# A change to a kernel

A Trainium2 kernel in Tile. Each change is traced through the code before it is run; then its result is given, and at the end why.

## The inputs

From the reference program:

~~~python
D_MODEL = 1024
BATCH = 1
SEQ = 512
DEPTH = 2
CTX_LEN = 256
GRID_W = 64
HEAD_DIM = 64
FOURIER_W = 256
FOURIER_GROUPS = 4
ATTN_HEADS = 6
ATTN_KV_HEADS = 2
ATTN_GROUP = ATTN_HEADS // ATTN_KV_HEADS
ATTN_W = ATTN_HEADS * HEAD_DIM
KV_W = ATTN_KV_HEADS * HEAD_DIM
RWKV_HEADS = 6
RWKV_W = RWKV_HEADS * HEAD_DIM
MIX_W = FOURIER_W + ATTN_W + RWKV_W
WINDOW = 128
BLOCK = 128
ROPE_BASE = 10000.0
DECAY_LORA = 64
ICLR_LORA = 64
GATE_LORA = 128
CONV_W = 3
FFN_DIM = 2752
N_MOD = 9
NORM_EPS = 1e-6
GN_EPS = 64e-5
IN_WIDTHS = (FOURIER_W, ATTN_W, KV_W, KV_W, RWKV_W, RWKV_W, RWKV_W, DECAY_LORA, DECAY_LORA, ICLR_LORA, ICLR_LORA, GATE_LORA)
IN_W = FOURIER_W + ATTN_W + 2 * KV_W + 3 * RWKV_W + 2 * DECAY_LORA + 2 * ICLR_LORA + GATE_LORA
kernel_name = 'hybrid_fourier_swa_rwkv7_prefix_dit'
_drawn_inputs = setup_inputs
def setup_inputs(seed: int = 0) -> dict:
    key = jax.random.key(seed)
    ks = jax.random.split(key, 32)
    L, D, F = DEPTH, D_MODEL, FFN_DIM
    f32 = jnp.float32
    def nrm(i, shape, scale):
        return jax.random.normal(ks[i], shape, f32) * scale
    return {
        'x': nrm(0, (BATCH, SEQ, D), 1.0),
        'c': nrm(1, (BATCH, D), 1.0),
        'ctx': nrm(2, (BATCH, CTX_LEN, D), 1.0),
        'c_ctx': nrm(3, (D,), 1.0),
        'mod_w': nrm(4, (L, D, N_MOD * D), 0.5 * D ** -0.5),
        'mod_b': nrm(5, (L, N_MOD * D), 0.02),
        'norm_g': 1.0 + nrm(6, (L, 6, D), 0.05),
        'ffn1_wi': nrm(7, (L, D, 2 * F), D ** -0.5),
        'ffn1_wo': nrm(8, (L, F, D), F ** -0.5),
        'mix_w_in': nrm(9, (L, D, IN_W), D ** -0.5),
        'mix_w_out': nrm(10, (L, MIX_W, D), MIX_W ** -0.5),
        'attn_sink': nrm(11, (L, ATTN_HEADS), 0.5),
        'rwkv_conv': nrm(12, (L, CONV_W, 3 * RWKV_W), 0.2).at[:, CONV_W // 2].add(1.0),
        'rwkv_w0': jax.random.uniform(ks[13], (L, 2, RWKV_W), f32, -6.0, 1.0),
        'rwkv_w2': nrm(14, (L, 2, DECAY_LORA, RWKV_W), 0.1),
        'rwkv_a0': nrm(15, (L, 2, RWKV_W), 0.5),
        'rwkv_a2': nrm(16, (L, 2, ICLR_LORA, RWKV_W), 0.5 * ICLR_LORA ** -0.5),
        'rwkv_g2': nrm(17, (L, GATE_LORA, RWKV_W), GATE_LORA ** -0.5),
        'rwkv_k_k': 0.85 + nrm(18, (L, RWKV_W), 0.05),
        'rwkv_k_a': 1.0 + nrm(19, (L, RWKV_W), 0.05),
        'rwkv_r_k': nrm(20, (L, RWKV_HEADS, HEAD_DIM), 0.1),
        'rwkv_ln_g': 1.0 + nrm(21, (L, RWKV_W), 0.05),
        'rwkv_ln_b': nrm(22, (L, RWKV_W), 0.02),
        'ffn2_wi': nrm(23, (L, D, 2 * F), D ** -0.5),
        'ffn2_wo': nrm(24, (L, F, D), F ** -0.5),
    }
def setup_inputs(seed=0):
    import zlib
    import numpy as np
    out = dict(_drawn_inputs(seed))
    spreads = {}
    factors = {'attn_sink': 64.0,
     'rwkv_w2': 4.426,
     'rwkv_k_k': 15.117,
     'rwkv_k_a': 3.852,
     'rwkv_ln_g': 13.609,
     'rwkv_ln_b': 33.991}
    for name, (base, spread) in spreads.items():
        noise = np.random.default_rng([zlib.crc32(name.encode()), seed]).standard_normal(out[name].shape)
        drawn = base * np.exp(spread * noise) if base else spread * noise
        out[name] = jnp.asarray(drawn.astype(out[name].dtype))
    for name, factor in factors.items():
        out[name] = (out[name] * factor).astype(out[name].dtype)
    return out
~~~

## The kernel

This version passes the check below. Parts that the changes do not touch are left out, as marked.

~~~python
from contextlib import ExitStack
import numpy as np
import concourse.bass as bass
import concourse.tile as tile
from concourse import mybir
F32 = mybir.dt.float32
F32R = mybir.dt.float32r
BF = mybir.dt.bfloat16
AF = mybir.ActivationFunctionType
OP = mybir.AluOpType
AX = mybir.AxisListType
PS = bass.MemoryType.PSUM
DR = bass.MemoryType.DRAM
D, S, CL, DEPTH, FFN = 1024, 512, 256, 2, 2752
NT = S + CL
FT = [(i, min(128, FFN - i)) for i in range(0, FFN, 128)]
LAT = [("l", i) for i in range(4)]
CTX = [("c", i) for i in range(2)]
def r32(ap):
    return ap.bitcast(F32)
class Net:
    def __init__(self, ctx, tc, a, out):
        self.ctx, self.tc, self.nc, self.a, self.out = ctx, tc, tc.nc, a, out
        nc = self.nc
        P = lambda n, **k: ctx.enter_context(self.pool(n, **k))
# ... lines 26 to 28 left out
        self.dp = P("dram", bufs=1, space=DR)
        self.dma = nc.sync.dma_start
        cp = self.cp
        self.ident = self.const("ident", [128, 128])
        self.eps = cp.tile([128, 1], F32, name="eps")
# ... lines 34 to 40 left out
    marks = None
    def mark(self, label):
        if self.marks is not None:
            self.marks.append((label, self.nc.next_id()))
    def pool(self, name, bufs=1, **k):
        if k.get("space") != DR:
            k["reuse_waits"] = "tile"
        return self.tc.tile_pool(name=name, bufs=bufs, **k)
    def const(self, name, shape, key=None):
        t = self.cp.tile(shape, F32, name=name)
        self.dma(t, self.a[key or name])
        return t
    def layer_params(self, l):
        nc, a = self.nc, self.a
        st = self.xp.tile([128, 128], F32, name="prow", tag="prow", bufs=2)
# ... lines 56 to 62 left out
        ps = self.pst.tile([128, 512], F32, name="pm", tag="m")
        nc.tensor.transpose(ps[:, :128], st, self.ident)
        pc = self.cp.tile([128, 96], F32, name=f"pcol", bufs=2)
        nc.vector.tensor_copy(pc, ps[:, :96])
        return pc
    def cond(self):
        nc = self.nc
        rows = self.xp.tile([16, 128], F32, name="crow", tag="prow", bufs=2)
        self.dma(rows[0:8], self.a["c"][0].rearrange("(k p) -> k p", p=128))
        self.dma(rows[8:16], self.a["c_ctx"].rearrange("(k p) -> k p", p=128))
        sl = self.xp.tile([16, 128], F32, name="crow2", tag="prow", bufs=2)
        nc.scalar.activation(sl, rows, AF.Silu)
        ps = self.pst.tile([128, 512], F32, name="pm", tag="m")
        nc.tensor.transpose(ps[:, :16], sl, self.ident[:16, :16])
        cT = self.cp.tile([128, 16], F32, name="cT")
        nc.vector.tensor_copy(cT, ps[:, :16])
        self.cT = cT
        self.cTz = self.cp.tile([128, 8, 32], F32, name="cTz")
# ... lines 81 to 84 left out
    def mod_tiles(self, l):
        if l not in self.md:
            self.md[l] = [self.dp.tile([2, D], F32, name=f"md{l}_{m}") for m in range(9)]
            self.mcol[l] = self.cp.tile([128, 2, 9, 8], F32, name="mcol", bufs=2)
    def mod_steps(self, l, m, wp, pf):
        nc = self.nc
        self.mod_tiles(l)
        steps = []
        for h in range(2):
            cs = slice(m * D + h * 512, m * D + (h + 1) * 512)
            st = {}
            def part(q, cs=cs, st=st):
                self.mark('mod')
                w = wp.tile([128, 4, 512], F32, name="wmod", bufs=2)
                self.dma(w, self.a["mod_w"][l, q * 512:(q + 1) * 512, cs].rearrange("(k p) c -> p k c", p=128))
                if q == 0:
                    st["ps"] = pf([128, 512])
                for g in range(4):
                    r = slice(32 * g, 32 * g + 32)
                    nc.tensor.matmul(st["ps"][r], lhsT=self.cTz[:, 4 * q + g], rhs=w[:, g], start=(q == 0), stop=(q == 1),
                                     tile_position=(0, 32 * g))
            def total(h=h, cs=cs, st=st):
                self.mark('modt')
                acc = wp.tile([128, 512], F32, name="macc", bufs=1)
                nc.scalar.copy(acc, st["ps"])
                self.dma(acc[2:3], self.a["mod_b"][l:l + 1, cs])
                ps = pf([128, 512])
                if m in (2, 5, 8):
                    nc.tensor.matmul(ps[0:2], lhsT=self.sel4, rhs=acc, start=True, stop=True)
                    row = wp.tile([2, 512], F32, name="mrow", bufs=1)
                    nc.scalar.copy(row, ps[0:2])
                    self.dma(self.md[l][m][:, h * 512:(h + 1) * 512], row)
                else:
                    for s in range(4):
                        nc.tensor.matmul(ps[:, 2 * s:2 * s + 2], lhsT=acc[:, s * 128:(s + 1) * 128], rhs=self.sel4, start=True, stop=True)
                    nc.scalar.copy(self.mcol[l][:, :, m, 4 * h:4 * h + 4], ps[:, :8].rearrange("p (s t) -> p t s", t=2))
            steps += [lambda part=part: part(0), lambda part=part: part(1), total]
        return steps
    def mod(self, l, ms, stg):
        nc = self.nc
        self.mod_tiles(l)
        ps = self.pst.tile([128, 512], F32, name="pmod", tag="m")
        nch = 2 * len(ms)
        br = self.xp.tile([128, 512], F32, name="brow", tag="xn")
# ... lines 129 to 132 left out
        for kt in range(8):
            ts = []
            for m in ms:
                t = stg.tile([128, D], F32, name="stg", tag="stg")
# ... lines 137 to 142 left out
        mr = self.xp.tile([128, 512], F32, name="mrow", tag="mrow", bufs=1)
# ... lines 144 to 149 left out
        pt = self.pst.tile([128, 4, 128], F32, name="pmT", tag="m")
# ... lines 151 to 156 left out
    def norm_cols(self, l, n, m_shift, m_scale):
        nc = self.nc
        pc, mc = self.pcol[l], self.mcol[l]
        A = self.sp.tile([128, 2, 8], F32, name="acol", tag="acol", bufs=2)
        g = pc[:, n * 8:(n + 1) * 8]
        for s in range(2):
            nc.vector.scalar_tensor_tensor(A[:, s], mc[:, s, m_scale], 1.0, g, op0=OP.add, op1=OP.mult)
        return {"l": (A[:, 0], mc[:, 0, m_shift]), "c": (A[:, 1], mc[:, 1, m_shift])}
    def gate_row(self, l, n, m, s, half):
        nc = self.nc
        t = self.xp.tile([128, D], F32, name="grow" + s, tag="grow" + s, bufs=1)
        src = self.md[l][m][(0 if s == "l" else 1), :]
        self.dma(t, bass.AP(tensor=src.tensor, offset=src.offset, ap=[[0, 128], [1, D]]))
        gb = self.xp.tile([128, D], F32, name="xn", tag="xn")
        src = self.a["norm_g"][l, n]
        self.dma(gb, bass.AP(tensor=src.tensor, offset=src.offset, ap=[[0, 128], [1, D]]))
        nc.vector.scalar_tensor_tensor(t, t, half, gb, op0=OP.mult, op1=OP.mult)
        return t
    def rstd(self, x):
        nc = self.nc
        junk = self.xp.tile([128, D], BF, name="junk", tag="junk", bufs=1)
        ss = self.sp.tile([128, 1], F32, name="ss")
        nc.scalar.activation(junk, x, AF.Square, accum_out=ss)
        sd = self.sp.tile([128, 1], F32, name="sd")
        nc.scalar.activation(sd, ss, AF.Sqrt, bias=self.eps, scale=1.0 / D)
        rs = self.sp.tile([128, 1], F32, name="rs")
        nc.vector.reciprocal(rs, sd)
        return rs
    def new_h(self):
        self.hT = {}
        for s, n in (("l", S), ("c", CL)):
            for p in ("h", "o"):
                self.hT[s, p] = self.hp.tile([128, 8, n], F32R, name=f"h{s}{p}", tag=f"h{s}{p}")
        self.xn = {}
    def prenorm(self, t, x, cols):
# ... lines 192 to 194 left out
        xn = self.xp.tile([128, D], F32, name="xn", tag="xn")
# ... lines 196 to 199 left out
        A, B = cols[s]
        pair = [self.xn[s, i - 1], xn]
        n0 = (i - 1) * 128
        for k2 in range(4):
            ps = self.pst.tile([128, 2, 256], F32, name="ptr", tag="b")
# ... lines 205 to 208 left out
            for k in range(2):
                kt = 2 * k2 + k
                f = self.xp.tile([128, 256], F32, name="hf", tag="hf", bufs=2)
# ... lines 212 to 215 left out
    def load_x(self, t):
        x = self.xp.tile([128, D], F32, name="xt", tag="xt")
        self.dma(x, self.xsrc[t])
        return x
    def start_norm(self, toks, cols):
        self.new_h()
        for t in toks:
            self.prenorm(t, self.load_x(t), cols)
    def residual(self, t, o, grow, name):
        nc = self.nc
        rs = self.rstd(o)
        x = self.load_x(t)
        nc.vector.scalar_tensor_tensor(o, o, rs, grow, op0=OP.mult, op1=OP.mult)
        nc.vector.tensor_add(x, x, o)
        return x
    def keep_x(self, t, x, name):
        d = self.dp.tile([128, D], F32, name=f"{name}_{t[0]}{t[1]}")
        self.dma(d, x)
        self.xsrc[t] = d
    def split_w(self, src, shape, w=None):
        nc = self.nc
        p = shape[0]
        t = self.rp.tile([128] + shape[1:], F32, name="stg", tag="stg", bufs=self.ring[0])
        self.dma(t[:p], src)
        h = self.rp.tile([128] + shape[1:], F32R, name="wh", tag="wh", bufs=self.ring[1])
        o = self.rp.tile([128] + shape[1:], F32R, name="wo", tag="wo", bufs=self.ring[1])
        nc.scalar.copy(h[:p], t[:p])
        nc.vector.tensor_sub(o[:p], t[:p], r32(h[:p]))
        return h, o
    def ffn(self, l, wi, wo, toks, post, mods=()):
# ... lines 246 to 249 left out
        wo = wo[l]
        mods = list(mods)
        with self.pool("ffn", bufs=1) as fp, self.pool("ring", side="right") as rp:
            self.rp, self.ring = rp, (3, 6)
            acc = {t: fp.tile([128, D], F32, name=f"acc{t[0]}{t[1]}") for t in toks}
            hT = self.hT
            chunks = [FT[i:i + 4] for i in range(0, len(FT), 4)]
            for ci, ch in enumerate(chunks):
                g = []
                for c0, w in ch:
                    gw = self.split_w(wi[:, :, c0:c0 + w], [128, 8, w])
                    uw = self.split_w(wi[:, :, FFN + c0:FFN + c0 + w], [128, 8, w])
                    pg = self.pst.tile([128, 512], F32, name="pg", tag="a")
                    pu = self.pst.tile([128, 512], F32, name="pu", tag="a")
                    def prod(ps, ww, s):
                        n = 0
                        for kt in range(8):
                            for wp, hp in ((0, "h"), (0, "o"), (1, "h")):
                                nc.tensor.matmul(ps[:w], lhsT=ww[wp][:, kt, :w], rhs=hT[s, hp][:, kt, :],
                                                 start=(n == 0), stop=(n == 23))
                                n += 1
                    prod(pg, gw, "l")
                    prod(pu, uw, "l")
                    sg = fp.tile([128, NT], F32, name="sg", bufs=2)
# ... lines 274 to 276 left out
                    if ctxs:
                        n = NT
                        pc = self.pst.tile([128, 2, CL], F32, name="pc", tag="c")
# ... lines 280 to 283 left out
                    gh = fp.tile([128, NT], F32R, name="gh", bufs=4)
                    go = fp.tile([128, NT], F32R, name="go", bufs=4)
# ... lines 286 to 291 left out
                for t in toks:
                    t0 = t[1] * 128 + (S if t[0] == "c" else 0)
                    for hf in range(2):
                        cs = slice(hf * 512, hf * 512 + 512)
                        ps = self.pst.tile([128, 512], F32, name="po", tag="b")
# ... lines 297 to 308 left out
    def mixer(self, l, need_ctx):
        nc, tc, a = self.nc, self.tc, self.a
        self.l = l
        self.need_ctx = need_ctx
        win = a["mix_w_in"][l].rearrange("(k p) c -> p k c", p=128)
        hT = self.hT
        with self.pool("mixo", bufs=1) as mo:
            self.mo = mo
            self.sink = mo.tile([128, 2, 6], F32, name="sink")
# ... lines 318 to 320 left out
            w2t = [mo.tile([102, 384], F32, name=f"w2t{z}") for z in range(2)]
# ... lines 322 to 326 left out
            a2t = mo.tile([128, 384], F32, name="a2t")
            self.dma(a2t, a["rwkv_a2"][l].rearrange("z r c -> (z r) c"))
            g2t = mo.tile([128, 384], F32, name="g2t")
            self.dma(g2t, a["rwkv_g2"][l])
            oka = mo.tile([128, 3], F32, name="oka")
            pc = self.pcol[l]
            nc.vector.tensor_scalar(oka, pc[:, 84:87], -0.5, 1.0, op0=OP.mult, op1=OP.add)
            sel = mo.tile([128, 3, 6], F32, name="sel")
            self.dma(sel, a["sel"])
            tw = [mo.tile([(102, 65)[z], NT], F32, name=f"tw{z}") for z in range(2)]
            for z in range(2):
                nc.gpsimd.memset(tw[z][64:65], 1.0)
            za = mo.tile([128, NT], F32, name="za")
            self.zgd = self.dp.tile([128, NT], F32, name=f"zgd{l}")
            self.mixd = [self.dp.tile([128, NT], F32, name=f"mixd{l}_{i}") for i in range(8)]
            self.rw = dict(w2t=w2t, a2t=a2t, g2t=g2t, oka=oka, tw=tw, za=za, sel=sel)
            bones = mo.tile([128, 128], F32, name="bones")
            self.dma(bones, a["bones"])
            self.rkd = self.dp.tile([128, 6, NT], F32, name=f"rkd{l}")
            self.bvd = self.dp.tile([128, 3, NT], F32, name=f"bvd{l}")
            self.vtd = self.dp.tile([2, 64, 12, 3, 64], F32, name=f"vtd{l}")
            self.qd = self.dp.tile([128, 3, NT], F32, name=f"qd{l}")
            wm = mo.tile([128, 2, 128], F32, name="wm")
            self.dma(wm, a["wmask"])
            kf = mo.tile([128, NT], F32, name="kf")
            vt = mo.tile([128, 6, 128], F32, name="vt")
            self.att = (wm, kf, vt)
            with self.pool("ring", side="right") as rp, self.pool("psi", bufs=1, space=PS) as pi:
                self.rp, self.ring = rp, (3, 3)
                self.at = lambda shape, name="at": pi.tile(shape, F32, name=name, tag="at", bufs=5)
                def proj(c0, ctxs=True, lat=True):
                    pieces = c0 if isinstance(c0, list) else [(c0, 128)]
                    t = rp.tile([128, 8, 128], F32, name="stg", tag="stg", bufs=3)
# ... lines 360 to 363 left out
                    h = rp.tile([128, 8, 128], F32R, name="wh", tag="wh", bufs=3)
                    lo = rp.tile([128, 8, 128], F32R, name="wo", tag="wo", bufs=3)
# ... lines 366 to 368 left out
                    for s, n in (("l", S), ("c", CL)):
# ... lines 370 to 372 left out
                        ps = pi.tile([128, 512], F32, name="pi" + s, tag="pi" + s, bufs=2 if s == "l" else 1)
# ... lines 374 to 383 left out
                for z in range(2):
                    t = rp.tile([102, 384], F32, name="selT", bufs=1)
                    self.dma(t[96:102], a["selT"])
                    nc.gpsimd.tensor_mul(w2t[z][96:102], w2t[z][96:102], t[96:102])
                def unit_keys():
                    parts = ((0, 512), (512, 256))
                    ss = [self.at([128, 512]) for _ in parts]
                    for p in range(3):
                        sq = rp.tile([128, NT], F32, name="sqk", tag="t3", bufs=2)
# ... lines 393 to 400 left out
                def conv(i, cv, ctxs):
                    pl, pcx = proj(896 + 128 * i, ctxs=ctxs)
                    w = [pc[:, 48 + 9 * j + i:49 + 9 * j + i] for j in range(3)]
                    for ps, c in ((pl, cv[:, :S]), (pcx, cv[:, S:])):
                        if ps is None:
                            continue
                        nc.scalar.mul(c, ps, w[1])
                        nc.vector.scalar_tensor_tensor(c[:, 1:], ps[:, :-1], w[0], c[:, 1:], op0=OP.mult, op1=OP.add)
                        nc.vector.scalar_tensor_tensor(c[:, :-1], ps[:, 1:], w[2], c[:, :-1], op0=OP.mult, op1=OP.add)
                    return cv
                n = NT if need_ctx else S
                ck = []
                for p in range(3):
                    ck.append(conv(3 + p, rp.tile([128, NT], F32, name=f"ck{p}", bufs=1), True))
# ... lines 415 to 424 left out
                zg = rp.tile([128, NT], F32, name="zg", tag="t3", bufs=2)
# ... lines 426 to 432 left out
                for p in range(3):
                    r = conv(p, rp.tile([128, NT], F32, name="r", bufs=1), need_ctx)
                    self.dma(self.rkd[:, p, :n], r[:, :n])
                    v = conv(6 + p, rp.tile([128, NT], F32, name="v", bufs=1), True)
                    vk = rp.tile([128, 6, 2, 64], F32, name="vk", tag="t3", bufs=2)
# ... lines 438 to 453 left out
    def qkv(self, l, proj, need_ctx):
        self.mark('qkv')
        nc, at, rp = self.nc, self.at, self.rp
        wm, kf, vt = self.att
        cos = rp.tile([128, S], F32, name="cos", bufs=1)
        sin = rp.tile([128, S], F32, name="sin", bufs=1)
        perm = rp.tile([128, 128], F32, name="perm", bufs=1)
# ... lines 461 to 463 left out
        def rope(ps, dst):
            raw = rp.tile([128, S], F32, name="raw", bufs=2)
            nc.scalar.copy(raw, ps)
            p2 = at([128, S])
            nc.tensor.matmul(p2, lhsT=perm, rhs=raw, start=True, stop=True)
            nc.vector.tensor_mul(dst, raw, cos)
            nc.vector.tensor_mul(raw, p2, sin)
            nc.gpsimd.tensor_add(dst, dst, raw)
# ... lines 472 to 474 left out
        vf = rp.tile([128, NT], F32, name="vf", tag="t3", bufs=2)
# ... lines 476 to 478 left out
        for t0, n in ((0, 4), (4, 2)):
# ... lines 480 to 483 left out
        for i in range(3):
            pl, pcx = proj([(256 + 64 * i, 64), (256 + 64 * (3 + i), 64)], ctxs=need_ctx)
            q = rp.tile([128, NT], F32, name="q", tag="t3", bufs=2)
# ... lines 487 to 491 left out
    def attention(self, need_ctx, at):
# ... lines 493 to 495 left out
        def scores(b, i, kv):
# ... lines 497 to 503 left out
            if kv == 0:
                q = ap.tile([128, 128], F32, name="q", bufs=2)
# ... lines 506 to 508 left out
            den = ap.tile([128, 4], F32, name="den", bufs=2)
            mx = ap.tile([128, 3], F32, name="mx", bufs=2)
# ... lines 511 to 527 left out
            p = ap.tile([128, 640], F32, name="pr", bufs=2)
# ... lines 529 to 539 left out
        def outputs(b, i, kv):
# ... lines 541 to 543 left out
            pb = ap.tile([128, 640], F32, name="ptb", bufs=1)
            for j0 in range(0, len(kbs), 4):
                w = min(4, len(kbs) - j0)
                pt = at([128, 4, 128])
                for j in range(w):
                    nc.tensor.transpose(pt[:, j], p[:, (j0 + j) * 128:(j0 + j + 1) * 128], self.ident)
                (nc.scalar.copy if j0 else nc.vector.tensor_copy)(
                    pb[:, j0 * 128:(j0 + w) * 128], pt.rearrange("q a b -> q (a b)")[:, :w * 128])
            o = at([128, 128])
            for j, kb in enumerate(kbs):
                nc.tensor.matmul(o[r], lhsT=vt[:, kb, r], rhs=pb[:, j * 128:(j + 1) * 128],
                                 start=(j == 0), stop=(j == len(kbs) - 1))
            ob = ap.tile([128, 128], F32, name="ob", bufs=2)
            nc.scalar.copy(ob[r], o[r])
            self.dma(self.mixd[2 + i][r, b * 128:b * 128 + 128], ob[r])
        units = [(b, i, kv) for b in ((4, 5, 0, 1, 2, 3) if need_ctx else range(4)) for i in range(3) for kv in range(2)]
        for j, u in enumerate(units + [None]):
            if u:
                steps.append(lambda u=u: scores(*u))
            if j:
                steps.append(lambda u=units[j - 1]: outputs(*u))
        return steps
    def fourier(self, l, proj, need_ctx):
        self.mark('fou')
        nc, tc, at = self.nc, self.tc, self.at
        nt = 6 if need_ctx else 4
        with self.pool("fou", side="right") as fp:
            ch = fp.tile([128, 256], F32, name="chan")
            self.dma(ch, self.a["dftc"])
            tl = fp.tile([128, 2, 4, S], F32, name="dftl")
            self.dma(tl, self.a["dftl"])
            if need_ctx:
                tcx = fp.tile([128, 2, 2, CL], F32, name="dftx")
                self.dma(tcx, self.a["dftx"])
            for g in range(2):
                f = fp.tile([128, NT], F32, name="f", bufs=2)
# ... lines 580 to 583 left out
                zz = fp.tile([128, nt, 256], F32, name="zz")
# ... lines 585 to 589 left out
                for s, t0, n, tab in (("l", 0, 4, tl), ("c", 4, 2, None)):
# ... lines 591 to 597 left out
                    for t in range(n):
                        for cs in range(2):
                            nc.tensor.matmul(p[:, :w], lhsT=zz[:, t0 + t, cs * 128:(cs + 1) * 128], rhs=tab[:, cs, t],
                                             start=(k == 0), stop=(k == 2 * n - 1))
                            k += 1
                    o = fp.tile([128, 512], F32, name="fo", bufs=1)
                    nc.vector.tensor_copy(o[:, :w], p[:, :w])
                    self.dma(self.mixd[g][:, t0 * 128:t0 * 128 + w], o[:, :w])
    def rwkv(self, l, need_ctx):
        self.mark('rw')
        nc, tc, a = self.nc, self.tc, self.a
        R = self.rw
        tw, za, w2t, pc = R["tw"], R["za"], R["w2t"], self.pcol[l]
        kappa = float(np.exp(np.float64(-0.5)))
        with self.pool("rw", bufs=1) as rp, self.pool("psr", bufs=1, space=PS) as pp:
            pa = lambda shape: pp.tile(shape, F32, name="pa", tag="pa", bufs=2)
            pb = lambda shape: pp.tile(shape, F32, name="pb", tag="pb", bufs=2)
            pz = lambda shape: pp.tile(shape, F32, name="pz", tag="pz", bufs=1)
            at = lambda shape: pp.tile(shape, F32, name="at", tag="at", bufs=2)
            pf = lambda shape: pp.tile(shape, F32, name="pf", tag="pf", bufs=1)
            cst = {}
            for n, shape in (("tri", [128, 2, 128]), ("mkb", [128, 2, 64]), ("mka", [128, 2, 64]), ("mko", [128, 2, 64]),
                             ("cen", [128, 128])):
                cst[n] = rp.tile(shape, F32, name=n)
                self.dma(cst[n], a[n])
            sel = R["sel"]
            gneps = rp.tile([128, 1], F32, name="gneps")
            nc.vector.memset(gneps, 64e-5)
            hka = rp.tile([128, 3], F32, name="hka")
            nc.vector.tensor_scalar(hka, pc[:, 84:87], 0.5, None, op0=OP.mult)
            ha0 = rp.tile([128, 6], F32, name="ha0")
# ... lines 629 to 633 left out
            DX = [rp.tile([128, 12, 64], F32, name=f"DX{i}") for i in range(2)]
            for t in DX:
                nc.gpsimd.memset(t, 0.0)
            KIs = [rp.tile([128, 4, 128], F32, name=f"KI{i}") for i in range(2)]
# ... lines 638 to 641 left out
            def newZ(gi):
                if gi not in Z:
                    Z[gi] = rp.tile([128, 4, 3, 2, 64], F32, name="Z", bufs=2)
                return Z[gi]
            def stage_a(gi, z, t0, want_y):
                self.mark(f"A{gi}")
                W = 128 if want_y else 64
                MG = rp.tile([128, 3, 4, 2, 128], F32, name="MG", bufs=2)
                HB = self.hp.tile([128, 4096], F32, name="HB", tag=("hlh", "hlo")[gi % 2])
                BL, AA = (HB[:, i:i + 1536].rearrange("q (p c n) -> q p c n", p=3, c=4) for i in (0, 1536))
                LAB = HB[:, 3072:3840].rearrange("q (u n) -> q u n", n=64)
# ... lines 653 to 656 left out
                kr = rp.tile([128, 6, 256], F32, name="kr", bufs=2)
                self.dma(kr[:, i0:], self.rkd[:, i0:, t0:t0 + 256])
                sg = []
                for t in range(2):
                    ps = pa([128, 384])
                    mm(ps, tw[z][:65, t0 + t * 128:t0 + (t + 1) * 128], w2t[z][:65])
                    q = rp.tile([128, 384], F32, name="sg", bufs=2)
# ... lines 664 to 666 left out
                for p in range(3):
# ... lines 668 to 672 left out
                    ep = rp.tile([128, 4, 65], F32, name="ep", bufs=2)
                    em = rp.tile([128, 256], F32, name="em", bufs=2)
# ... lines 675 to 680 left out
                    kn = rp.tile([128, 256], F32, name="kn", bufs=2)
                    nc.vector.tensor_mul(kn, k, pn)
                    av = rp.tile([128, 256], F32, name="av", bufs=2)
# ... lines 684 to 689 left out
                    At = rp.tile([128, 4, 64], F32, name="At", bufs=2)
                    nc.vector.tensor_mul(At, c4(kn), ep[:, :, exc])
                    kd = rp.tile([128, 256], F32, name="kd", bufs=2)
# ... lines 693 to 695 left out
                    KI = KIs[p % 2]
                    Kt = KI[:, :, :64]
                    Bt = rp.tile([128, 4, 64], F32, name="Bt", bufs=2)
# ... lines 699 to 731 left out
            def stage_v(gi, t0):
                zt = newZ(gi)
                for h, rr in halves:
                    self.dma(zt[halves[1 - h][1], :, :, h, :], self.vtd[h, :, t0 // 64:t0 // 64 + 4])
            def stage_b(gi, z):
                self.mark(f"B{gi}")
                G = sets[gi]
                LAB = G["LAB"]
                HC = self.hp.tile([128, 2048], F32, name="HC", tag=("hch", "hco")[gi % 2])
                NM, Q = (HC[:, i:i + 768].rearrange("q (u n) -> q u n", n=64) for i in (0, 768))
                LB, XB = (HC[:96, i:i + 256].rearrange("q (t s) -> q t s", t=16) for i in (1536, 1792))
                nc.gpsimd.tensor_mul(NM, LAB, cst["mko"][:, z][:, None, :].to_broadcast([128, 12, 64]))
                blocks = [(hb, slice(hb * 16, hb * 16 + 16), slice(hb % 4 * 16, hb % 4 * 16 + 16)) for hb in range(8)]
                d0 = self.dp.tile([8, 12, 16, 16], F32, name=f"d0_{l}_{gi}")
                for hb, r, c in blocks:
                    self.dma(d0[hb].rearrange("u t s -> t u s"), LAB[r, :, c])
                self.dma(LB.rearrange("g t s -> g (t s)"), d0.rearrange("g u t s -> (g u) (t s)"))
                self.dma(XB.rearrange("p a b -> p (a b)"), a["eye16"])
                tmp = G["tmp"]
                e = nc.vector
                for k in range(15):
                    n, w = 15 - k, k + 1
                    if z == 0:
                        ro, co, i = slice(k + 1, 16), slice(0, w), k
                    else:
                        ro, co, i = slice(0, n), slice(n, 16), n
                    tv = tmp[:, :n * w].rearrange("p (a b) -> p a b", b=w)
                    e.tensor_mul(tv, LB[:, i, ro][:, :, None].to_broadcast([96, n, w]),
                                 XB[:, i, co][:, None, :].to_broadcast([96, n, w]))
                    e.tensor_add(XB[:, ro, co], XB[:, ro, co], tv)
                d1 = self.dp.tile([8, 12, 16, 16], F32, name=f"d1_{l}_{gi}")
                self.dma(d1.rearrange("g u a b -> (g u) (a b)"), XB.rearrange("p a b -> p (a b)"))
                X = DX[gi % 2]
                for hb, r, c in blocks:
                    self.dma(X[r, :, c], d1[hb].rearrange("u a b -> a u b"))
                G.update(NM=NM, Q=Q, D=X)
            def stage_c(gi, z, want_y):
                self.mark(f"C{gi}")
                G = sets[gi]
                MG, D, AA, BL, NM, Q = (G[n] for n in ("MG", "D", "AA", "BL", "NM", "Q"))
                W = 128 if want_y else 64
# ... lines 773 to 778 left out
                def prod(w, r, p):
                    ps = pb([128, 4, 128])
                    for c in range(4):
                        for h, rr in halves:
                            mm(ps[rr, c, :W], w[rr, 4 * p + c], r[rr, c, :W])
                    return ps[:, :, :W]
                U = {}
# ... lines 786 to 788 left out
                for it in range(3):
                    for p in range(3):
                        ps = prod(Q, U[p], p)
                        U[p] = rp.tile([128, 4, 128], F32, name="U", bufs=3)
# ... lines 793 to 800 left out
            def chain(gi, z, t0, want_y, more):
# ... lines 802 to 810 left out
                for si, c in enumerate(order):
# ... lines 812 to 817 left out
                    if si == 3:
                        carry[z] = rp.tile([128, 3, 64], F32, name=f"S{z}", bufs=1)
# ... lines 820 to 824 left out
                if want_y:
                    first = t0 not in ys
                    if first:
                        ys[t0] = rp.tile([128, 3, 256], F32, name="y", bufs=2)
# ... lines 829 to 839 left out
            def readout(gi, t0):
                self.mark('read')
                ts = slice(t0, t0 + 256)
                y = ys[t0]
                sq, bn = (sets[gi]["HB"][:, i:i + 768].rearrange("q (p n) -> q p n", p=3) for i in (0, 768))
                zg = rp.tile([128, 256], F32, name="zg", bufs=1)
                self.dma(zg, self.zgd[:, ts])
                self.dma(bn, self.bvd[:, :, ts])
                for p0, n in ((0, 2), (2, 1)):
                    ps = pz([128, 2, 256])
                    for p in range(n):
                        mm(ps[:, p], cst["cen"], y[:, p0 + p])
                    nc.scalar.activation(sq[:, p0:p0 + n], ps[:, :n], AF.Square)
                    nc.vector.tensor_copy(y[:, p0:p0 + n], ps[:, :n])
                ps = pz([128, 256])
                for p in range(3):
                    mm(ps[96:102], sel[:, p], sq[:, p], p == 0, p == 2)
                rs = rp.tile([102, 256], F32, name="rs", bufs=1)[96:102]
                nc.scalar.activation(rs, ps[96:102], AF.Sqrt, bias=gneps[96:102], scale=1.0 / 64)
                nc.vector.reciprocal(rs, rs)
                for p in range(3):
                    ps = pz([128, 2, 256])
                    mm(ps[:, 0], w2t[1][96:102, p * 128:(p + 1) * 128], rs)
                    mm(ps[:, 1], R["g2t"][:, p * 128:(p + 1) * 128], zg)
                    nc.vector.tensor_mul(sq[:, p], y[:, p], ps[:, 0])
                    nc.vector.scalar_tensor_tensor(sq[:, p], sq[:, p], pc[:, 90 + p:91 + p], bn[:, p], op0=OP.add, op1=OP.add)
                    nc.vector.tensor_mul(sq[:, p], sq[:, p], ps[:, 1])
                    self.dma(self.mixd[5 + p][:, ts], sq[:, p])
            groups = [(0, S, need_ctx, True), (1, S, need_ctx, True), (0, 0, True, True), (1, 256, True, True),
                      (0, 256, True, False), (1, 0, True, False)]
            def pre(gi):
                z, t0, wy, _ = groups[gi]
                stage_a(gi, z, t0, wy)
                stage_v(gi, t0)
                stage_b(gi, z)
            units = self.attention(need_ctx, at)
            done = {1: S, 4: 256, 5: 0}
            nu = len(units)
            extra = []
            for ll, ms in ((l, (5, 6, 7, 8)), (l + 1, range(5))):
                for m in ms:
                    if ll < DEPTH:
                        extra += self.mod_steps(ll, m, rp, pf)
            ne = len(extra)
            def fill(upto):
                while units and nu - len(units) < upto * nu:
                    units.pop(0)()
                    while extra and ne - len(extra) < ne * (nu - len(units)) / nu:
                        extra.pop(0)()
            fill(0.1)
            pre(0)
            fill(0.25)
            pre(1)
            for gi, (z, t0, wy, more) in enumerate(groups):
                fill((gi + 2) / 7)
                stage_c(gi, z, wy)
                chain(gi, z, t0, wy, more)
                if gi in done and (need_ctx or gi != 1):
                    readout(gi, done[gi])
                if gi + 2 < 6:
                    pre(gi + 2)
    def out_proj(self, l, need_ctx, post):
        self.mark('out')
        nc, tc = self.nc, self.tc
        n = NT if need_ctx else S
        wo = self.a["mix_w_out"][l]
        with self.pool("ring", side="right") as rp:
            gs, ws = [], []
            for k in range(8):
                t = rp.tile([128, D], F32, name="stg", tag="stg", bufs=2)
                if 2 <= k < 5:
                    i = k - 2
                    self.dma(t[0:64], wo[256 + 64 * i:320 + 64 * i])
                    self.dma(t[64:128], wo[448 + 64 * i:512 + 64 * i])
                else:
                    self.dma(t, wo[k * 128:(k + 1) * 128])
                wh = rp.tile([128, D], F32R, name=f"wh{k}")
                wl = rp.tile([128, D], F32R, name=f"wl{k}")
                nc.scalar.copy(wh, t)
                nc.vector.tensor_sub(wl, t, r32(wh))
                ws.append((wh, wl))
            for k in range(8):
                m = rp.tile([128, NT], F32, name="stg", tag="stg", bufs=2)
                self.dma(m[:, :n], self.mixd[k][:, :n])
                mh = rp.tile([128, NT], F32R, name=f"mh{k}")
                ml = rp.tile([128, NT], F32R, name=f"ml{k}")
                nc.scalar.copy(mh[:, :n], m[:, :n])
                nc.vector.tensor_sub(ml[:, :n], m[:, :n], r32(mh[:, :n]))
                gs.append((mh, ml))
            for t in LAT + (CTX if need_ctx else []):
                t0 = t[1] * 128 + (S if t[0] == "c" else 0)
                o = rp.tile([128, D], F32, name="o", bufs=1)
                for hf in range(2):
                    cs = slice(hf * 512, hf * 512 + 512)
                    ps = self.pst.tile([128, 512], F32, name="po", tag="a")
                    k = 0
                    for (mh, ml), (wh, wl) in zip(gs, ws):
                        for g, w in ((mh, wh), (ml, wh), (mh, wl)):
                            nc.tensor.matmul(ps, lhsT=g[:, t0:t0 + 128], rhs=w[:, cs], start=(k == 0), stop=(k == 23))
                            k += 1
                    nc.scalar.copy(o[:, cs], ps)
                post(t, o)
    def main(self):
        st = ExitStack()
        self.xp = st.enter_context(self.pool("x", bufs=2))
        ps = st.enter_context(self.pool("ps", bufs=1, space=PS))
        bufs = {"a": 4, "b": 2, "c": 1, "m": 1}
        class PT:
            def tile(self, shape, dt, name, tag):
                return ps.tile(shape, dt, name=name, tag=tag, bufs=bufs[tag])
        self.pst = PT()
        return st
    def stager(self, rp):
        net = self
        class R:
            def tile(self, shape, dt, name, tag):
                return rp.tile(shape, dt, name=name, tag=tag, bufs=net.ring[0])
        return R()
    def run(self, stop=None):
# ... lines 959 to 961 left out
        def grows(l, n, m, streams, half):
            for s in streams:
                self.grow[s] = self.gate_row(l, n, m, s, half)
        def mods(l, *ms):
            return lambda rp: self.mod(l, ms, self.stager(rp))
        def after(nxt, first):
            st = {}
            def post(t, o):
                x = self.residual(t, o, self.grow[t[0]], first)
                if stop == first:
                    d = self.out[0, t[1] * 128:(t[1] + 1) * 128, :]
                    if t[0] == "l":
                        self.dma(d, x)
                    return
                if nxt is None:
                    self.dma(self.out[0, t[1] * 128:(t[1] + 1) * 128, :], x)
                    return
                if not st:
                    self.new_h()
                    st["c"] = self.norm_cols(*nxt)
                if not (t[0] == "c" and first == f"x1_{DEPTH - 1}"):
                    self.keep_x(t, x, first)
                self.prenorm(t, x, st["c"])
            return post
        with self.main():
            self.cond()
            self.pcol[0] = self.layer_params(0)
            with self.pool("ms", bufs=4) as mp:
                self.mod(0, (0, 1), mp)
            self.start_norm(LAT + CTX, self.norm_cols(0, 0, 0, 1))
            hooks = [mods(0, 2, 3), mods(0, 4),
                     lambda rp: grows(0, 1, 2, "lc", 0.5)]
            self.ffn(0, a["ffn1_wi"], a["ffn1_wo"], LAT + CTX, after((0, 2, 3, 4), "x1_0"), hooks)
        if stop == "x1_0":
            return
        for l in range(DEPTH):
            lastl = l == DEPTH - 1
            toks = LAT if lastl else LAT + CTX
            ss = "l" if lastl else "lc"
            self.mixer(l, not lastl)
            with self.main():
                grows(l, 3, 5, ss, 1.0)
                self.out_proj(l, not lastl, after((l, 4, 6, 7), f"x2_{l}"))
                if stop == f"x2_{l}":
                    return
# ... lines 1007 to 1010 left out
                    def h0(rp):
                        self.pcol[l + 1] = self.layer_params(l + 1)
# ... lines 1013 to 1020 left out
def consts():
# ... lines 1022 to 1026 left out
    col = np.tile(np.arange(64), S // 64).astype(f)
# ... lines 1028 to 1035 left out
    def dft(n):
        t = 2 * np.pi * (np.outer(np.arange(n), np.arange(n)) % n) / n
        return np.cos(t), np.sin(t)
    cc, cs = dft(64)
# ... lines 1040 to 1059 left out
    c["eye16"] = np.tile(np.eye(16, dtype=f).reshape(1, 256), (96, 1))
    return {n: np.ascontiguousarray(v, dtype=f) for n, v in c.items()}
_INS = ['x', 'c', 'ctx', 'c_ctx', 'mod_w', 'mod_b', 'norm_g', 'ffn1_wi', 'ffn1_wo', 'mix_w_in', 'mix_w_out',
        'attn_sink', 'rwkv_conv', 'rwkv_w0', 'rwkv_w2', 'rwkv_a0', 'rwkv_a2', 'rwkv_g2', 'rwkv_k_k', 'rwkv_k_a',
        'rwkv_r_k', 'rwkv_ln_g', 'rwkv_ln_b', 'ffn2_wi', 'ffn2_wo']
def build(inputs, stop=None):
# ... lines 1066 to 1070 left out
    for name, v in data.items():
        arrays[f"in_{name}_dram"] = v
        args[name] = nc.dram_tensor(f"in_{name}_dram", v.shape, mybir.dt.from_np(v.dtype), kind="ExternalInput").ap()
    out = nc.dram_tensor("out_0_dram", (1, S, D), F32, kind="ExternalOutput").ap()
# ... lines 1075 to 1077 left out
def kernel(**inputs):
    from concourse.bass_utils import run_bass_kernel_spmd as _run
    nc, arrays = build(inputs)
    r = _run(nc, [arrays], core_ids=[0])
    return r.results[0]["out_0_dram"]
~~~

## The check

Each version is built for the chip and then run in the instruction-level simulator with its race detector on. The run must end, and the outputs must be finite and agree with the reference within bounds. A version can fail by a data race, a semaphore race, a deadlock, NaN or inf, wrong values, a read of memory that it has not written, or a refusal by the build. The simulator fills memory that was never written with NaN and refuses most reads of bytes that still belong to an earlier tile. Tile gives a tile its slot at its first write; tiles of one tag take their slots in the order in which the code first writes them, while other ready work may be reordered; a deadlock over slots is found when the kernel is built.

## Change 1, to the kernel above

~~~diff
--- before.py
+++ after.py
@@ -338,7 +338,8 @@
                 nc.gpsimd.memset(tw[z][64:65], 1.0)
             za = mo.tile([128, NT], F32, name="za")
             self.zgd = self.dp.tile([128, NT], F32, name=f"zgd{l}")
-            self.mixd = [self.dp.tile([128, NT], F32, name=f"mixd{l}_{i}") for i in range(8)]
+            self.mixd = self.dp.tile([128, 8, NT], F32, name=f"mixd{l}")
+            self.part = [self.dp.tile([128, D], F32, name=f"part{l}_{i}") for i in range(6)]
             self.rw = dict(w2t=w2t, a2t=a2t, g2t=g2t, oka=oka, tw=tw, za=za, sel=sel)
             bones = mo.tile([128, 128], F32, name="bones")
             self.dma(bones, a["bones"])
@@ -555,7 +556,7 @@
                                  start=(j == 0), stop=(j == len(kbs) - 1))
             ob = ap.tile([128, 128], F32, name="ob", bufs=2)
             nc.scalar.copy(ob[r], o[r])
-            self.dma(self.mixd[2 + i][r, b * 128:b * 128 + 128], ob[r])
+            self.dma(self.mixd[r, 2 + i, b * 128:b * 128 + 128], ob[r])
         units = [(b, i, kv) for b in ((4, 5, 0, 1, 2, 3) if need_ctx else range(4)) for i in range(3) for kv in range(2)]
         for j, u in enumerate(units + [None]):
             if u:
@@ -602,7 +603,7 @@
                             k += 1
                     o = fp.tile([128, 512], F32, name="fo", bufs=1)
                     nc.vector.tensor_copy(o[:, :w], p[:, :w])
-                    self.dma(self.mixd[g][:, t0 * 128:t0 * 128 + w], o[:, :w])
+                    self.dma(self.mixd[:, g, t0 * 128:t0 * 128 + w], o[:, :w])
     def rwkv(self, l, need_ctx):
         self.mark('rw')
         nc, tc, a = self.nc, self.tc, self.a
@@ -864,7 +865,11 @@
                     nc.vector.tensor_mul(sq[:, p], y[:, p], ps[:, 0])
                     nc.vector.scalar_tensor_tensor(sq[:, p], sq[:, p], pc[:, 90 + p:91 + p], bn[:, p], op0=OP.add, op1=OP.add)
                     nc.vector.tensor_mul(sq[:, p], sq[:, p], ps[:, 1])
-                    self.dma(self.mixd[5 + p][:, ts], sq[:, p])
+                    if t0 == 0:
+                        nc.scalar.copy(self.tail[0][:, p], sq[:, p])
+                        nc.vector.tensor_sub(self.tail[1][:, p], sq[:, p], r32(self.tail[0][:, p]))
+                if t0:
+                    self.dma(self.mixd[:, 5:, ts], sq)
             groups = [(0, S, need_ctx, True), (1, S, need_ctx, True), (0, 0, True, True), (1, 256, True, True),
                       (0, 256, True, False), (1, 0, True, False)]
             def pre(gi):
@@ -874,18 +879,33 @@
                 stage_b(gi, z)
             units = self.attention(need_ctx, at)
             done = {1: S, 4: 256, 5: 0}
-            nu = len(units)
-            extra = []
+            order = [4, 5, 0, 1, 2, 3] if need_ctx else [0, 1, 2, 3]
+            stack = ExitStack()
+            mods, outs = [], [(qt, t) for qt in range(4) for t in order]
+            mp = stack.enter_context(self.pool("mods", side="right"))
             for ll, ms in ((l, (5, 6, 7, 8)), (l + 1, range(5))):
                 for m in ms:
                     if ll < DEPTH:
-                        extra += self.mod_steps(ll, m, rp, pf)
-            ne = len(extra)
-            def fill(upto):
-                while units and nu - len(units) < upto * nu:
+                        mods += self.mod_steps(ll, m, mp, pf)
+            nu, ne, no = len(units), len(mods), len(outs)
+            fl = {}
+            def fill(x):
+                n = int(min(1, x / 0.75) * nu)
+                while len(mods) > ne * (1 - x / 0.5) and mods:
+                    if nu - len(units) < n * (ne - len(mods)) / ne:
+                        units.pop(0)()
+                    else:
+                        mods.pop(0)()
+                while nu - len(units) < n:
                     units.pop(0)()
-                    while extra and ne - len(extra) < ne * (nu - len(units)) / nu:
-                        extra.pop(0)()
+                if not mods and "op" not in fl:
+                    stack.close()
+                    fl["op"] = stack.enter_context(self.pool("outp", side="right"))
+                while outs and not mods and no - len(outs) < no * (x - 0.5) / 0.5:
+                    qt, t = outs.pop(0)
+                    while nu - len(units) <= 6 * order.index(t) + 6 and units:
+                        units.pop(0)()
+                    self.out_part(qt, t, fl, pf)
             fill(0.1)
             pre(0)
             fill(0.25)
@@ -898,46 +918,67 @@
                     readout(gi, done[gi])
                 if gi + 2 < 6:
                     pre(gi + 2)
+            stack.close()
+    def wout(self, rp, stg, l, k, cs, name):
+        nc, wo = self.nc, self.a["mix_w_out"][l]
+        n = cs.stop - cs.start
+        t = rp.tile([128, n], F32, name=stg, bufs=2)
+        if 2 <= k < 5:
+            i = k - 2
+            self.dma(t[0:64], wo[256 + 64 * i:320 + 64 * i, cs])
+            self.dma(t[64:128], wo[448 + 64 * i:512 + 64 * i, cs])
+        else:
+            self.dma(t, wo[k * 128:(k + 1) * 128, cs])
+        w = [rp.tile([128, n], F32R, name=f"{name}{j}") for j in range(2)]
+        nc.scalar.copy(w[0], t)
+        nc.vector.tensor_sub(w[1], t, r32(w[0]))
+        return w
+    def split_mix(self, rp, src, n, bufs):
+        nc = self.nc
+        x = rp.tile([128, n, 128], F32, name="om", bufs=bufs)
+        self.dma(x, src)
+        m = [rp.tile([128, n, 128], F32R, name=f"om{j}", bufs=bufs) for j in range(2)]
+        nc.scalar.copy(m[0], x)
+        nc.gpsimd.tensor_sub(m[1], x, r32(m[0]))
+        return m
+    def out_part(self, qt, t, fl, pf):
+        self.mark('outp')
+        nc, rp, l = self.nc, fl["op"], self.l
+        cs = slice(qt * 256, qt * 256 + 256)
+        if qt not in fl:
+            fl[qt] = [self.wout(rp, "ostg", l, k, cs, f"ow{k}") for k in range(5)]
+        m = self.split_mix(rp, self.mixd[:, :5, t * 128:t * 128 + 128], 5, 1)
+        ps = pf([128, 256])
+        n = 0
+        for k in range(5):
+            for g, w in ((0, 0), (1, 0), (0, 1)):
+                nc.tensor.matmul(ps, lhsT=m[g][:, k], rhs=fl[qt][k][w], start=(n == 0), stop=(n == 14))
+                n += 1
+        o = rp.tile([128, 256], F32, name="oo", bufs=1)
+        nc.scalar.copy(o, ps)
+        self.dma(self.part[t][:, cs], o)
     def out_proj(self, l, need_ctx, post):
         self.mark('out')
         nc, tc = self.nc, self.tc
-        n = NT if need_ctx else S
-        wo = self.a["mix_w_out"][l]
         with self.pool("ring", side="right") as rp:
-            gs, ws = [], []
-            for k in range(8):
-                t = rp.tile([128, D], F32, name="stg", tag="stg", bufs=2)
-                if 2 <= k < 5:
-                    i = k - 2
-                    self.dma(t[0:64], wo[256 + 64 * i:320 + 64 * i])
-                    self.dma(t[64:128], wo[448 + 64 * i:512 + 64 * i])
+            ws = [self.wout(rp, "stg", l, k, slice(0, D), f"w{k}") for k in range(5, 8)]
+            for t in (CTX if need_ctx else []) + [LAT[i] for i in (2, 3, 0, 1)]:
+                t0 = t[1] * 128 + (S if t[0] == "c" else 0)
+                if t0 < 256:
+                    m = [x[:, :, t0:t0 + 128] for x in self.tail]
                 else:
-                    self.dma(t, wo[k * 128:(k + 1) * 128])
-                wh = rp.tile([128, D], F32R, name=f"wh{k}")
-                wl = rp.tile([128, D], F32R, name=f"wl{k}")
-                nc.scalar.copy(wh, t)
-                nc.vector.tensor_sub(wl, t, r32(wh))
-                ws.append((wh, wl))
-            for k in range(8):
-                m = rp.tile([128, NT], F32, name="stg", tag="stg", bufs=2)
-                self.dma(m[:, :n], self.mixd[k][:, :n])
-                mh = rp.tile([128, NT], F32R, name=f"mh{k}")
-                ml = rp.tile([128, NT], F32R, name=f"ml{k}")
-                nc.scalar.copy(mh[:, :n], m[:, :n])
-                nc.vector.tensor_sub(ml[:, :n], m[:, :n], r32(mh[:, :n]))
-                gs.append((mh, ml))
-            for t in LAT + (CTX if need_ctx else []):
-                t0 = t[1] * 128 + (S if t[0] == "c" else 0)
-                o = rp.tile([128, D], F32, name="o", bufs=1)
+                    m = self.split_mix(rp, self.mixd[:, 5:, t0:t0 + 128], 3, 2)
+                o = rp.tile([128, D], F32, name="o", bufs=2)
+                self.dma(o, self.part[t0 // 128])
                 for hf in range(2):
                     cs = slice(hf * 512, hf * 512 + 512)
                     ps = self.pst.tile([128, 512], F32, name="po", tag="a")
-                    k = 0
-                    for (mh, ml), (wh, wl) in zip(gs, ws):
-                        for g, w in ((mh, wh), (ml, wh), (mh, wl)):
-                            nc.tensor.matmul(ps, lhsT=g[:, t0:t0 + 128], rhs=w[:, cs], start=(k == 0), stop=(k == 23))
-                            k += 1
-                    nc.scalar.copy(o[:, cs], ps)
+                    n = 0
+                    for k in range(3):
+                        for g, w in ((0, 0), (1, 0), (0, 1)):
+                            nc.tensor.matmul(ps, lhsT=m[g][:, k], rhs=ws[k][w][:, cs], start=(n == 0), stop=(n == 8))
+                            n += 1
+                    nc.vector.tensor_add(o[:, cs], o[:, cs], ps)
                 post(t, o)
     def main(self):
         st = ExitStack()
@@ -998,10 +1039,14 @@
             lastl = l == DEPTH - 1
             toks = LAT if lastl else LAT + CTX
             ss = "l" if lastl else "lc"
+            tail = ExitStack()
+            tp = tail.enter_context(self.pool("tail", side="right"))
+            self.tail = [tp.tile([128, 3, 256], F32R, name=f"tail{j}") for j in range(2)]
             self.mixer(l, not lastl)
             with self.main():
                 grows(l, 3, 5, ss, 1.0)
                 self.out_proj(l, not lastl, after((l, 4, 6, 7), f"x2_{l}"))
+                tail.close()
                 if stop == f"x2_{l}":
                     return
                 if lastl:
~~~

### Trace

1. Diff, in order.
- mixer: eight DRAM tiles `mixd{l}_{i}` become one `[128, 8, NT]`; six DRAM tiles `part{l}_{i}` `[128, D]` are added.
- attention `outputs` and `fourier`: the stores go to `mixd[r, 2 + i, ...]` and `mixd[:, g, ...]`.
- readout: for `t0 == 0` the result is split into `self.tail[0/1]`; otherwise one DMA goes to `mixd[:, 5:, ts]`.
- rwkv: a right-side pool "mods", later "outp"; `fill` paces attention steps, modulation steps and new `out_part` calls, with PSUM tag "pf".
- new `wout`, `split_mix`, `out_part`; `out_proj` now uses rows 5..7 only and adds `part`.
- run: a right-side pool "tail", two F32R tiles `[128, 3, 256]`, closed after `out_proj`.

2. mixd shapes. `sq` is `HB[:, 0:768]` viewed `[128, 3, 256]`; `mixd[:, 5:, ts]` is `[128, 3, 256]`. `ob[r]` is `[64, 128]`, as is `mixd[r, 2 + i, b*128:b*128+128]`. `o[:, :w]` matches `mixd[:, g, ...]`. Row 2+i for i = 0..2 gives 2..4, g gives 0..1, readout 5..7, so all eight rows have an owner. Shapes close.

3. tail. Writer: readout with `t0 == 0`, that is gi = 5 by `done = {1: S, 4: 256, 5: 0}`. For p = 0..2 both tiles get `[:, p]`, all 256 columns. Reader: `out_proj` for t0 = 0 and 128, after `self.mixer` in program order. ScalarE copies to F32R, VectorE subtracts; both operands are in SBUF. For the lower part `r32` reads the rounded copy that was just written, and Tile orders the two engines. This closes on `if t0 == 0`.

4. Pools. `stack` holds "mods", is closed when `mods` is empty, and is then re-entered with "outp"; a Python ExitStack may be reused after `close()`. "tail" was opened earlier on the right, so "mods" and "outp" sit above it and leave first. Modulation tiles need 2 × 8 KiB + 2 + 2 = 20 KiB per partition, formerly in "rw". "outp" needs 10 × 1 KiB weights, 2 KiB staging, 7.5 KiB `om` tiles and 1 KiB `oo` = 20.5 KiB. Tail adds 6 KiB. The full total cannot be formed, since stage_a, attention and `__init__` are partly left out.

5. Slots. `wout` names `ow00..ow41` carry one slot each. `outs` is ordered quarter-major, so quarter 0's weights are last read before quarter 1's are first written. `om`, `om0`, `om1`, `oo` have one slot, each freed by the reader in the same call. "pf" has one slot: `out_part` starts only with `not mods`, so no half-done modulation group (part 0, part 1, total) holds it. No cycle appears here.

6. Matmul groups. `out_part` sums 5 × 3 = 15 products, start at n = 0, stop at n = 14. `out_proj` sums 9, start at 0, stop at 8. Each group has its own PSUM tile, 1 KiB and 2 KiB per partition, within a bank. Closes.

7. Does `out_part` read mixd rows 0..4 only after they are written? Rows 0 and 1 come from fourier, called in a left-out part of mixer; the printed code does not place that call, so it is left aside. Rows 2..4 come from the attention steps, and the guard is
`while nu - len(units) <= 6 * order.index(t) + 6 and units: units.pop(0)()`.
What does one entry of `units` count here? The list returned by `attention` is `steps`, not its local `units`. Its loop appends `scores` for each unit and then `outputs` of the preceding one. Thus the sequence is S0, S1, O0, S2, O1, ... O_k has index 2k+2, except the last, which is at 2k+1.

8. Numbers, layer 0. There are 6 blocks × 3 × 2 = 36 units, so 72 steps from the printed loop (assuming the left-out opening of attention only starts the list). A token block at position idx needs outputs 6·idx..6·idx+5, the last at index 12·idx+12, so 12·idx+13 popped steps (72 for idx 5). The guard ensures only 6·idx+7. The guard is therefore too weak by about half; only the pacing could save it.

9. Pacing, first trips. fill(0.1): n = int(0.1333·72) = 9; the out threshold is negative and mods remain. fill(0.25): n = 24. fill(2/7) and fill(3/7): `mods` is still nonempty, as `ne * (1 - x/0.5)` is positive. No output parts yet.

10. Middle trip, gi = 2: x = 4/7. The mods threshold is negative, so all are drained. n = int(0.7619·72) = 54. "outp" opens. Outs run while the count is below 24·0.1429 = 3.43, so four: (0,4), (0,5), (0,0), (0,1). The last has idx 3 and needs 49 popped; 54 suffices. This trip is clean.

11. Trip gi = 3: x = 5/7. n = int(0.9524·72) = int(68.57) = 68. Outs run while the count is below 24·0.4286 = 10.29, so up to eleven. The fifth is (0,2), idx 4, needing 61: covered. The sixth is (0,3), idx 5, needing 72. The guard tests `68 <= 36`, false, so nothing more is popped. Steps 0..67 have run; O32 is index 66, O33 is 68, O34 is 70, O35 is 71.
Units 33, 34, 35 are block b = 3 with (i, kv) = (1,1), (2,0), (2,1). Their stores into `mixd[64:128, 3, 384:512]` and `mixd[:, 4, 384:512]` have not been issued.

12. Can anything else supply those bytes? `split_mix(rp, self.mixd[:, :5, 384:512], 5, 1)` reads all of them. mixd is a fresh DRAM tile in layer 0, and `self.mixd[r, 2 + i, ...]` is the only printed store to rows 2..4. Tile tracks dependencies in traced order: a store traced after the load becomes a write-after-read, not a producer. The load thus takes never-written bytes on any schedule. If the left-out opening of attention added leading steps, the true need would rise with them.

13. Does layer 1 hold too? need_ctx is False: 48 steps, 16 outs. At x = 4/7, n = int(36.57) = 36 and three outs run; idx 2 needs 37 and the guard stops at `36 <= 18`. The same fault recurs, later.

14. out_proj. Contexts use part 4 and 5, latents 2, 3, 0, 1, by `t0 // 128`. Each part has all four quarters by fill(1), where the threshold is 24 (or 16 in layer 1). `prenorm` pairs (c0,c1), (l2,l3), (l0,l1), so the pair index i-1 exists. No further fault.

15. Weighing. Slots, shapes and pool nesting close as far as printed. The certain fault is in layer 0 at fill(5/7): block 3 is projected while three of its attention outputs are unissued, because the guard counts units where the list counts two steps per unit. The load reads DRAM that nothing has written, which the simulator holds as NaN. The forecast is a read of never-written memory; the same bytes could instead be reported as NaN on the way.

Verdict before the run: it reads memory that it has not written, or goes out of bounds (chance of passing: 4 in 100).

### Result

The version produced NaN or inf.

~~~text
NonfiniteError: mixd0_4636 has 24576 nan elements, 30%
~~~

## Trying a fix

Step 11 found this fault: `mixd0` lacks three unissued outputs, 3 × 64 × 128 = 24576 elements, 30% of the 128 × 5 × 128 load. The guard must count two steps per unit: 12·idx + 13 steps, or the whole list. This also cures step 13's case.

~~~diff
--- before.py
+++ after.py
@@ -904,5 +904,5 @@
                 while outs and not mods and no - len(outs) < no * (x - 0.5) / 0.5:
                     qt, t = outs.pop(0)
-                    while nu - len(units) <= 6 * order.index(t) + 6 and units:
+                    while nu - len(units) <= 12 * order.index(t) + 12 and units:
                         units.pop(0)()
                     self.out_part(qt, t, fl, pf)
~~~

At fill(5/7) of layer 0 the guard for block 3 now drains steps 68 to 71 before the load, so Tile sees the stores as producers. In layer 1 index 2 pops one step more and index 3 drains the list. No tile or space is added. The risk left is a second fault after this load, in layer 1 or in the new `out_proj`, which the first run never reached. Chance of passing: 85 in 100.

The patched version passed the check.

The run confirms that the corrected count gives every partial projection its attention outputs, and the check found no second fault in either layer; the patched version was not run on a chip. The patch cures the fault and orders no more than is needed. It gives up a little pacing: four attention steps are issued earlier in layer 0, one and then three in layer 1. No other printed place needs mending.

## Why change 1 failed

The rule that decides, from the code's traced order: a load traced before its store does not get the store's data, so every store that a load depends on has to be issued first. A chip would be harmed as well: the partial product would use stale DRAM bytes (not run). Before the change, `out_proj` read `mixd` only after `fill(1)` had popped every step, so no count guarded the read.

The trace in hindsight. Steps 7, 8 and 11 decided it and hold: two steps per unit, 72 needed, 68 issued.

The failing run reported the NaN, which step 15 named second, rather than a refused read; the cause is the same. It agrees with step 8's assumption that the left-out start of `attention` only starts the list, but does not prove it: with one leading step, 69 of 73 would have been issued and the same three outputs would have been missing. The patch's 12·idx + 13 rests on the same left-out lines. Its pass speaks against a leading step in layer 1: at fill(4/7) the patched guard for index 2 would have stopped at 37 of 49 steps, one short of the 38 needed.

Step 13's case in layer 1 was not reached in the failing run; the patched version lacks it, since its guard pops 37 steps there. Step 7 left the place of the fourier call open; with exactly 30% missing, rows 0 and 1 were written.

To carry over. When a consumer is interleaved with a list of deferred steps and guarded by a count, check that the guard counts the list's own entries and locate the last needed producer's index, including any lag such as `outputs` following the next `scores`.
